# A change to a kernel

A Trainium2 kernel in Tile for eight cores. Each change is traced through the code before it is run; then its result is given, and at the end why.

## The inputs

From the reference program:

~~~python
D_MODEL = 1024
BATCH = 1
SEQ = 256
DEPTH = 2
N_RET_HEADS = 4
RET_QK_DIM = D_MODEL // N_RET_HEADS
RET_V_DIM = 2 * RET_QK_DIM
RET_QK_TOTAL = N_RET_HEADS * RET_QK_DIM
RET_V_TOTAL = N_RET_HEADS * RET_V_DIM
RET_IN_WIDTH = 2 * RET_QK_TOTAL + 2 * RET_V_TOTAL
RET_CHUNK = 128
ROPE_BASE = 10000.0
POOL_WINDOWS = (2, 4, 8, 16)
POOL_GROUPS = len(POOL_WINDOWS)
POOL_GROUP_WIDTH = D_MODEL // POOL_GROUPS
D_FF = ((8 * D_MODEL // 3 + 255) // 256) * 256
N_EXPERTS = 8
TOP_K = 2
D_FF_EXPERT = 7 * D_MODEL // 2
MOE_BLOCK = 256
N_MOD = 6
EPS = 1e-6
N_A = (DEPTH + 1) // 2
N_B = DEPTH // 2
kernel_name = 'hybrid_retention_pool_moe_adaln'
_drawn_inputs = setup_float32
def setup_float32(seed: int = 0) -> dict:
    key = jax.random.key(0)
    ks = jax.random.split(key, 24)
    f32 = jnp.float32
    nrm = lambda k, shape, s: jax.random.normal(k, shape, f32) * s
    D = D_MODEL
    return {
        'x': nrm(ks[0], (BATCH, SEQ, D), 1.0),
        'c': nrm(ks[1], (BATCH, D), 1.0),
        'ada_w': nrm(ks[2], (DEPTH, D, N_MOD * D), 0.5 * D ** -0.5),
        'ada_b': nrm(ks[3], (DEPTH, N_MOD * D), 0.01),
        'norm_gain': 1.0 + nrm(ks[4], (DEPTH, 2, D), 0.05),
        'ret_w_in': nrm(ks[5], (N_A, D, RET_IN_WIDTH), D ** -0.5),
        'ret_gn_gain': 1.0 + nrm(ks[6], (N_A, RET_V_TOTAL), 0.05),
        'ret_w_out': nrm(ks[7], (N_A, RET_V_TOTAL, D), RET_V_TOTAL ** -0.5),
        'ffn_w_gate': nrm(ks[8], (N_A, D, D_FF), D ** -0.5),
        'ffn_w_up': nrm(ks[9], (N_A, D, D_FF), D ** -0.5),
        'ffn_w_down': nrm(ks[10], (N_A, D_FF, D), D_FF ** -0.5),
        'pool_w': nrm(ks[11], (N_B, POOL_GROUPS, POOL_GROUP_WIDTH, POOL_GROUP_WIDTH), POOL_GROUP_WIDTH ** -0.5),
        'pool_b': nrm(ks[12], (N_B, POOL_GROUPS, POOL_GROUP_WIDTH), 0.01),
        'pool_scale': 1.0 + nrm(ks[13], (N_B, D), 0.1),
        'moe_router': nrm(ks[14], (N_B, D, N_EXPERTS), D ** -0.5),
        'moe_w_gate': nrm(ks[15], (N_B, N_EXPERTS, D, D_FF_EXPERT), D ** -0.5),
        'moe_w_up': nrm(ks[16], (N_B, N_EXPERTS, D, D_FF_EXPERT), D ** -0.5),
        'moe_w_down': nrm(ks[17], (N_B, N_EXPERTS, D_FF_EXPERT, D), D_FF_EXPERT ** -0.5),
        'final_norm_gain': 1.0 + nrm(ks[18], (D,), 0.05),
    }
def setup_float32(seed=0):
    import zlib
    import numpy as np
    out = dict(_drawn_inputs(seed))
    spreads = {}
    factors = {'ada_b': 3.062, 'ret_gn_gain': 5.315, 'pool_b': 23.048, 'pool_scale': 2.676}
    for name, (base, spread) in spreads.items():
        noise = np.random.default_rng([zlib.crc32(name.encode()), seed]).standard_normal(out[name].shape)
        drawn = base * np.exp(spread * noise) if base else spread * noise
        out[name] = __import__('jax').numpy.asarray(drawn.astype(out[name].dtype))
    for name, factor in factors.items():
        out[name] = (out[name] * factor).astype(out[name].dtype)
    return out
def setup_inputs():
    return {k: jnp.asarray(v).astype(jnp.bfloat16) for k, v in setup_float32(0).items()}
~~~

## The kernel

This version passes the check below. Parts that the changes do not touch are left out, as marked.

~~~python
import numpy as np
import ml_dtypes
import concourse.bass as bass
from concourse import mybir
from concourse.replica_groups import get_cc_xor_peer_info
A8 = ("core_a", "core_b", "hbm")
BF = mybir.dt.bfloat16
F32 = mybir.dt.float32
ALU = mybir.AluOpType
ACT = mybir.ActivationFunctionType
AX = mybir.AxisListType
G8 = [list(range(8))]
EPS = 1e-6
def input_shard_spec():
    return {
        "ret_gn_gain": (None, A8),
        "ret_w_out": (None, A8, None),
        "ffn_w_gate": (None, None, A8),
        "ffn_w_up": (None, None, A8),
        "ffn_w_down": (None, A8, None),
        "pool_w": (None, ("core_a", "core_b"), None, "hbm"),
        "pool_b": (None, ("core_a", "core_b"), "hbm"),
# ... lines 23 to 28 left out
def _consts():
    bf = ml_dtypes.bfloat16
    half = 128
# ... lines 32 to 34 left out
    ident = np.eye(128)
    lstrict = np.triu(np.ones((128, 128)), 1)
    iota = np.tile(np.arange(240)[None, :], (128, 1))
    sel = np.full((128, 4), -1.0)
    for p in range(128):
        sel[p, 0] = 112 + 4 * (p % 16)
        sel[p, 1 + (p // 16) % 2] = 64 + 4 * (p % 16) + (p // 16) // 2
    qsum = np.zeros((128, 128))
# ... lines 43 to 53 left out
        lg = np.log1p(-(2.0 ** (-5.0 - h)))
# ... lines 55 to 66 left out
    f = lambda a: np.ascontiguousarray(a.astype(bf))
    return dict(a=f(shared_a), b=f(shared_b), c=f(shared_c), dec=f(dec), band=f(band),
                oh=np.ascontiguousarray(oh.astype(np.float32)))
def kernel(tc, ins, outs):
    E = mybir.EngineType
    with tc.manual_schedule(engines={E.PE, E.Activation, E.DVE, E.Pool, E.SP}):
        _kernel(tc, ins, outs)
def _kernel(tc, ins, outs):
    nc = tc.nc
    E = mybir.EngineType
    C = _consts()
    T = {k: nc.inline_tensor(v, name="cst_" + k) for k, v in C.items()}
    SYNC = mybir.DependencyInfo(mybir.DependencyClass.Sync, mybir.DependencyReason.DATA)
    with (tc.sbuf_pool(name="main", bufs=1) as P, tc.sbuf_pool(name="wts", bufs=18) as W,
          tc.psum_pool(name="ps", bufs=5) as PS):
        def blk():
            return W.tile([128, 4096], BF, tag="w8", name="w8")
        held, turn = [], [0]
        def bank(dtype=F32):
            if held:
                assert dtype == F32
                turn[0] += 1
                return held[turn[0] % len(held)]
            return PS.tile([128, 512 if dtype == F32 else 1024], dtype, tag="b", name="bk")
        def mm(out, l, r, start, stop):
            nc.tensor.matmul(out, lhsT=l, rhs=r, start=start, stop=stop)
        def tl(shape, dt, name, tag=None, bufs=None):
            if tag is None:
                return P.tile(shape, dt, name=name)
            return P.tile(shape, dt, tag=tag, bufs=bufs, name=name)
        def t1(shape, dt, name):
            return tl(shape, dt, name, "t1", 10)
        def t2(shape, dt, name):
            return tl(shape, dt, name, "t2", 4)
        def th(shape, dt, name):
            return tl(shape, dt, name, "thb", 6)
        V, A, G = nc.vector, nc.scalar, nc.gpsimd
        c8 = tl([8, 128], BF, "c8")
        A.dma_start(out=c8[:], in_=ins["c"].rearrange("o (a f) -> (o a) f", a=8))
        ident = tl([128, 128], BF, "ident")
        A.dma_start(out=ident[:], in_=T["a"][:, :])
        rows = tl([128, 128], BF, "rows")
        G.dma_start(out=rows[0:96], in_=ins["ada_b"].rearrange("l (m f) -> (l m) f", f=128))
        G.dma_start(out=rows[96:128], in_=ins["norm_gain"].rearrange("l j (s f) -> (l j s) f", f=128))
        stream = []
        lim = [4 * 256]
        def sload(out, in_):
            i = nc.sync.dma_start(out=out, in_=in_)
            kb = 2 * int(np.prod(out.shape)) // 1024
            stream.append((i, kb))
            tot = 0
            for n in range(len(stream) - 1, -1, -1):
                tot += stream[n][1]
                if tot > lim[0] and n < len(stream) - 1:
                    tc.add_manual_dep(i.ins, stream[n][0].ins.name, SYNC, reason="stream depth")
                    break
            return i
        def part_(t, o, n, **kw):
            v = t[:, o:o + n]
            return v.rearrange("p (a f) -> p a f", **kw) if kw else v
        def kload(dst, src, pieces):
            n = dst.shape[1]
            st = n // pieces
            for i in range(pieces):
                sload(dst[:, i * st:(i + 1) * st], src[:, i * st:(i + 1) * st])
        adv = [ins["ada_w"][l].rearrange("(kc p) f -> p kc f", p=128) for l in range(2)]
        BX = blk()
# ... lines 134 to 156 left out
        BB = blk()
        aB = part_(BB, 0, 4096, a=8)
        kload(aB, adv[0][:, :, bass.ds(pid * 512 + 2048, 512)], 4)
        BC, BD = blk(), blk()
# ... lines 161 to 188 left out
        lstrict, qsum, iota240, sel = cc_[:, 0:128], cc_[:, 128:256], cc_[:, 256:496], cc_[:, 496:500]
        iota = iota240[:, 0:128]
        zsel = tl([128, 240], BF, "zsel")
        x3w = tl([128, 2, 192], BF, "x3w")
        qsf = tl([128, 128], F32, "qsf")
        WG = ins["moe_w_gate"][0, 0].rearrange("(kc p) f -> p kc f", p=128)
        WU = ins["moe_w_up"][0, 0].rearrange("(kc p) f -> p kc f", p=128)
        WD = ins["moe_w_down"][0, 0].rearrange("(b p) f -> p b f", p=128)
        NG = 7
        moe_w = []
        def load_moe(g):
            if g < NG - 1:
                moe_w.append(tuple(part_(blk(), 0, 4096, a=a) for a in (8, 8, 4)))
            tg, tu, td = moe_w[g]
            if g < 3:
                kload(tg, WG[:, :, g * 512:g * 512 + 512], 8)
                kload(tu, WU[:, :, g * 512:g * 512 + 512], 8)
                for b in range(4):
                    for h in range(2):
                        sload(td[:, b, h * 512:h * 512 + 512], WD[:, g * 4 + b, h * 512:h * 512 + 512])
            else:
                kload(tg, WG[:, :, g * 512:g * 512 + 512], 4)
                kload(tu, WU[:, :, g * 512:g * 512 + 512], 4)
                if g < NG - 1:
                    kload(td, WD[:, g * 4:g * 4 + 4, :], 4)
                else:
                    for b in (0, 2):
                        sload(td[:, b:b + 2, 0:512], WD[:, g * 4 + b:g * 4 + b + 2, 0:512])
                    for q in (2, 3):
                        sload(td[:, :, q * 256:q * 256 + 256], WD[:, g * 4:g * 4 + 4, q * 256:q * 256 + 256])
# ... lines 219 to 221 left out
        G.dma_start(out=rows2[0:2], in_=ins["ret_gn_gain"].rearrange("o (b f) -> (o b) f", b=2))
        G.dma_start(out=rows2[2:3], in_=ins["pool_b"].rearrange("o g f -> (o g) f"))
        G.dma_start(out=rows2[3:4], in_=ins["pool_scale"][:, :])
        zz = tl([128, 512], BF, "zz")
        V.memset(zz[:], 0.0)
        ones = tl([128, 128], BF, "ones")
# ... lines 228 to 234 left out
        by = [PS.tile([128, 512], F32, tag=f"by{i}", bufs=1, name=f"by{i}") for i in range(3)]
        wm = by[2]
        def warm(n):
            for _ in range(n):
                mm(wm[:], zz[:, 0:128], zz[:], True, True)
        def table(f):
            A.activation(dmy[:], epst[:], f)
        def exchange(items, sems=1):
            outs_ = [it[0] for it in items]
            with tc.collective(replica_groups=G8, shared_outs=outs_, sems=sems) as cc:
                tot = [0] * sems
                dst = [[] for _ in range(sems)]
                for it in items:
                    d, s_, kind, pat = it[:4]
                    k = it[4] if len(it) > 4 else 0
                    tot[k] += cc.remote_dma_broadcast_einops(d, s_, remote_sem=cc.sems[k], **{kind: pat})
                    dst[k].append(d)
                for k in range(sems):
                    cc.wait_inc(cc.sems[k], tot[k], acquire=dst[k])
# ... lines 254 to 261 left out
        V.tensor_copy(out=ccol[:], in_=tp[:, 0:8])
# ... lines 263 to 265 left out
        V.tensor_copy(out=cols[:, 0:128], in_=tp2[:, 0:128])
# ... lines 267 to 270 left out
        def mod_mm(ws, name):
            pm = bank()
            i = 0
            for w in ws:
                for b in range(w.shape[2] // 128):
                    for kc in range(8):
                        mm(pm[:, i:i + 1], w[:, kc, b * 128:b * 128 + 128], ccol[:, kc:kc + 1], kc == 0, kc == 7)
                    i += 1
            t = tl([128, i], F32, name)
            V.tensor_copy(out=t[:], in_=pm[:, 0:i])
            r = tl([128, 8, i], F32, name + "r")
            return t, r
        def mod_finish(r, c0, n):
            V.tensor_add(out=modf[:, c0:c0 + 8 * n], in0=r[:].rearrange("p r j -> p (r j)"), in1=cols[:, c0:c0 + 8 * n])
            m0, m1 = c0 // 8, c0 // 8 + n
            V.tensor_copy(out=own[:, m0:m1], in_=mods[:, m0:m1, bass.ds(pidv, 1)].rearrange("p m o -> p (m o)"))
        def acol(l, m, gi, name):
            a = tl([128, 8], F32, name)
            V.scalar_tensor_tensor(out=a[:], in0=mods[:, l * 6 + m], scalar=1.0,
                                   in1=cols[:, 96 + gi * 8:104 + gi * 8], op0=ALU.add, op1=ALU.mult)
            return a
        def pick(a, name):
            o = tl([128, 1], F32, name)
            V.tensor_copy(out=o[:], in_=a[:, bass.ds(pidv, 1)])
            return o
        pidg = nc.gpsimd.partition_id()
        G.tensor_copy(out=xin[:], in_=xf[:, :, bass.ds(pidg * 128, 128)])
# ... lines 298 to 301 left out
        V.scalar_tensor_tensor(out=sqx[:, 0, 512:1024], in0=xf[:, 0, 512:1024], scalar=1.0, in1=xf[:, 0, 512:1024], op0=ALU.mult, op1=ALU.mult,
                               accum_out=ssh[:, 0:1])
        A.activation(sqx[:, 1, 0:512], xf[:, 1, 0:512], ACT.Square, accum_out=ssq[:, 1:2])
        V.scalar_tensor_tensor(out=sqx[:, 1, 512:1024], in0=xf[:, 1, 512:1024], scalar=1.0, in1=xf[:, 1, 512:1024], op0=ALU.mult, op1=ALU.mult,
                               accum_out=ssh[:, 1:2])
        V.tensor_add(out=ssq[:], in0=ssq[:], in1=ssh[:])
# ... lines 308 to 322 left out
        for kc in range(8):
# ... lines 324 to 352 left out
        def vg(c, o):
            for kc in range(8):
                mm(bv[c][:, o:o + 256], hn[:, kc, c * 128:c * 128 + 128], wvg[:, kc, o:o + 256], kc == 0, kc == 7)
            if o:
                A.activation(sg[:, c], bv[c][:, 256:512], ACT.Silu)
            else:
                V.tensor_copy(out=vs[:, c], in_=bv[c][:, 0:256])
# ... lines 360 to 367 left out
        V.tensor_mul(out=pt[:, 0:256], in0=bs[:, 0:256], in1=dec[:, 0:256])
        V.tensor_mul(out=pt[:, 256:384], in0=bs[:, 256:384], in1=dec[:, 256:384])
# ... lines 370 to 387 left out
        V.tensor_copy(out=cols[:, 128:132], in_=tpx[:, 0:4])
# ... lines 389 to 392 left out
        V.tensor_copy(out=x0[:], in_=tp3[:, 0:256])
        warm(9)
        gsu = tl([128, 4], F32, "gsu")
        V.tensor_add(out=gsu[:], in0=gsr[:, bass.ds(slot0, 1), :].rearrange("p o f -> p (o f)"),
                     in1=gsr[:, bass.ds(slot0 + 1, 1), :].rearrange("p o f -> p (o f)"))
        gm2 = tl([128, 2], F32, "gm2")
        V.scalar_tensor_tensor(out=gm2[:], in0=gsu[:, 0:2], scalar=1.0 / 512 / 512, in1=gsu[:, 0:2], op0=ALU.mult, op1=ALU.mult)
        gva = tl([128, 2], F32, "gva")
        V.scalar_tensor_tensor(out=gva[:], in0=gsu[:, 2:4], scalar=1.0 / 512, in1=gm2[:], op0=ALU.mult, op1=ALU.subtract)
        V.tensor_scalar(out=gva[:], in0=gva[:], scalar1=0.0, scalar2=None, op0=ALU.max)
# ... lines 403 to 405 left out
        V.scalar_tensor_tensor(out=gnb[:], in0=gsu[:, 0:2], scalar=-1.0 / 512, in1=grs[:], op0=ALU.mult, op1=ALU.mult)
        on = t1([128, 2, 256], BF, "on")
# ... lines 408 to 410 left out
        V.tensor_scalar(out=on[:, 0], in0=bo[0][:, 0:256], scalar1=grs[:, 0:1], scalar2=gnb[:, 0:1], op0=ALU.mult, op1=ALU.add)
# ... lines 412 to 416 left out
        V.tensor_scalar(out=y[:, 0], in0=by_[0][:, 0:256], scalar1=cols[:, 128:129], scalar2=None, op0=ALU.mult)
# ... lines 418 to 422 left out
        V.tensor_scalar(out=x0a[:], in0=x0[:], scalar1=a2o[:], scalar2=None, op0=ALU.mult)
        ga2 = tl([128, 1], F32, "ga2")
        V.tensor_mul(out=ga2[:], in0=own[:, 2:3], in1=a2o[:])
        ub1 = tl([128, 258], BF, "ub1")
        V.tensor_copy(out=ub1[:, 256:258], in_=own[:, 3:4].broadcast_to([128, 2]))
        def proj_rs(chunks, tag, extra=[], sems=1, mid=None):
            part = tl([128, 8, 256], BF, "pa" + tag, "part", 1)
            rec = tl([128, 8, 256], BF, "re" + tag, "rec", 1)
            n = len(chunks)
            def seg(bb, b, i0, i1):
                for i in range(i0, i1):
                    mm(bb[:, 0:256], chunks[i][0][:, b * 128:b * 128 + 128], chunks[i][1], i == 0, i == n - 1)
# ... lines 435 to 452 left out
        FB = ((0, 128), (128, 128), (256, 96))
        mm1 = {}
        def mid_o():
            mm1["t"] = mod_mm([aC, aD], "mC")
            warm(3)
        bb = proj_rs([(wo[:, 0], y[:, 0]), (wo[:, 1], y[:, 1])], "o", mid=mid_o)
        mC, mCr = mm1["t"]
        def residual_send(bb, g, ga, xo, xa, ub, w, tag, extra=[], pair=False):
            xn = tl([128, 256], F32, "x" + tag, "x", 3)
            warm(5)
# ... lines 463 to 487 left out
        def rstd_cols(sr, tag):
            sm = tl([128, 2], F32, "sm" + tag)
            V.tensor_reduce(out=sm[:], in_=sr[:].rearrange("p r f -> p f r"), axis=AX.X, op=ALU.add)
            rs = tl([128, 2], F32, "rs" + tag)
            A.activation(rs[:], sm[:], ACT.Abs_reciprocal_sqrt, bias=epst[:], scale=1.0 / 1024)
            return rs
        def row_bc(cols_, n, out, eng):
            bb = bank()
            for i in range(n):
                dg = th([128, 128], BF, "dg")
                V.tensor_scalar(out=dg[:], in0=ident[:], scalar1=cols_[:, i:i + 1], scalar2=None, op0=ALU.mult)
                mm(bb[:, i * 128:i * 128 + 128], ones[:], dg[:], True, True)
            eng(out=out, in_=bb[:, 0:n * 128])
# ... lines 501 to 568 left out
        bb = proj_rs([(fd[:, 0], act[:, 0]), (fd[:, 1], act[:, 1]), (fd[0:96, 2], act[0:96, 2])], "f", mid=mid_f)
# ... lines 570 to 572 left out
        V.tensor_scalar(out=x2b[:], in0=x2[:], scalar1=st3["gb"][:], scalar2=None, op0=ALU.add)
# ... lines 574 to 584 left out
        V.tensor_scalar(out=zt[:, 0:128], in0=bz[0][:, 0:128], scalar1=rs3[:, 0:1], scalar2=None, op0=ALU.mult)
# ... lines 586 to 605 left out
        V.tensor_copy(out=stt[:, 0:16], in_=bl[:, 0:16])
        V.tensor_copy(out=utx[:, 2:4], in_=x3t)
        str_ = tl([128, 8, 26], F32, "str_")
        h4 = tl([128, 8, 2, 128], BF, "h4", "hn", 1)
# ... lines 610 to 617 left out
        g2bc = tl([128, 1024], F32, "g2bc", "ur", 1)
# ... lines 619 to 622 left out
        V.tensor_reduce(out=sm[:], in_=str_[:].rearrange("p r f -> p f r"), axis=AX.X, op=ALU.add)
# ... lines 624 to 626 left out
        lg = tl([128, 2, 8], F32, "lg")
        mx = tl([128, 2, 8], F32, "mx")
        for c in range(2):
            V.scalar_tensor_tensor(out=lg[:, c], in0=sm[:, c * 8:c * 8 + 8], scalar=rs4[:, c:c + 1], in1=sm[:, 18:26],
                                   op0=ALU.mult, op1=ALU.add)
        for c in range(2):
            V.max(out=mx[:, c], in_=lg[:, c])
        le = lg[:, :, bass.ds(pidv, 1)].rearrange("p c o -> p (c o)")
        maskb = tl([128, 2], BF, "maskb")
        V.tensor_tensor(out=maskb[:], in0=le, in1=mx[:, :, 1], op=ALU.is_ge)
        bp_ = bank()
        mm(bp_[:, 0:1], lstrict, maskb[:, 0:1], True, True)
        mm(bp_[:, 1:2], lstrict, maskb[:, 1:2], True, False)
        mm(bp_[:, 1:2], ones[:], maskb[:, 0:1], False, True)
        posm = tl([128, 2], F32, "posm")
        big = tl([128, 2], F32, "big")
        V.tensor_scalar(out=big[:], in0=maskb[:], scalar1=-1000.0, scalar2=1000.0, op0=ALU.mult, op1=ALU.add)
        V.tensor_add(out=posm[:], in0=bp_[:, 0:2], in1=big[:])
        Gr = th([128, 2, 128], BF, "Gr")
        for c in range(2):
            V.tensor_scalar(out=Gr[:, c], in0=iota, scalar1=posm[:, c:c + 1], scalar2=rs4[:, c:c + 1],
                            op0=ALU.is_equal, op1=ALU.mult)
        warm(1)
        bh = [bank() for _ in range(4)]
        he = tl([128, 8, 128], BF, "he", "he", 1)
        for r in range(8):
            src = bh[r // 2][:, (r % 2) * 128:(r % 2) * 128 + 128]
            for c in range(2):
                mm(src, h4[:, r, c, :], Gr[:, c], c == 0, c == 1)
        for r in (0, 2, 1, 3, 4, 6, 5, 7):
            src = bh[r // 2][:, (r % 2) * 128:(r % 2) * 128 + 128]
            if (r // 2) % 2 == 0:
                V.tensor_scalar(out=he[:, r], in0=src, scalar1=mods[:, 9, r:r + 1], scalar2=None, op0=ALU.add)
            else:
                A.activation(he[:, r], src, ACT.Identity, bias=mods[:, 9, r:r + 1])
        mall = tl([128, 2, 8], BF, "mall")
        for c in range(2):
            V.tensor_scalar(out=mall[:, c], in0=lg[:, c], scalar1=mx[:, c, 1:2], scalar2=None, op0=ALU.is_ge)
        def choose_arm():
            bcn = bank()
            for c in range(2):
                mm(bcn[0:1, 0:8], ones[:, 0:1], mall[:, c], c == 0, c == 1)
            most = tl([1, 5], F32, "most")
            V.tensor_reduce(out=most[:, 0:1], in_=bcn[0:1, 0:8], axis=AX.X, op=ALU.max)
            V.tensor_scalar(out=most[:, 1:2], in0=most[:, 0:1], scalar1=10.5, scalar2=None, op0=ALU.is_ge)
            for i, lim_ in enumerate((128.5, 160.5)):
                V.scalar_tensor_tensor(out=most[:, 2 + i:3 + i], in0=most[:, 0:1], scalar=lim_, in1=most[:, 1 + i:2 + i], op0=ALU.is_ge, op1=ALU.add)
            cnt = tl([1, 1], mybir.dt.int32, "cnt")
            V.scalar_tensor_tensor(out=cnt[:], in0=most[:, 0:1], scalar=192.5, in1=most[:, 3:4], op0=ALU.is_ge, op1=ALU.add)
            return cnt
        df = tl([128, 2], F32, "df")
        V.tensor_sub(out=df[:], in0=mx[:, :, 0], in1=mx[:, :, 1])
        tnh = tl([128, 2], F32, "tnh")
        A.activation(tnh[:], df[:], ACT.Tanh, scale=0.5)
        ist = tl([128, 2], F32, "ist")
        V.tensor_tensor(out=ist[:], in0=le, in1=mx[:, :, 0], op=ALU.is_ge)
        V.tensor_scalar(out=ist[:], in0=ist[:], scalar1=1.0, scalar2=-0.5, op0=ALU.mult, op1=ALU.add)
        gt = tl([128, 2], F32, "gt")
        V.tensor_mul(out=gt[:], in0=ist[:], in1=tnh[:])
        V.tensor_scalar(out=gt[:], in0=gt[:], scalar1=0.5, scalar2=None, op0=ALU.add)
        Gg = th([128, 2, 128], BF, "Gg")
        for c in range(2):
            V.tensor_scalar(out=Gg[:, c], in0=iota, scalar1=posm[:, c:c + 1], scalar2=gt[:, c:c + 1],
                            op0=ALU.is_equal, op1=ALU.mult)
        SEG = ((0, 512), (512, 256), (768, 256))
        acs = {}
        GT = tl([128, 2, 128], BF, "GT")
        fgb = t1([128, 256], BF, "fgb")
        def down(g, C=128, bs=range(4)):
            ac, td = acs[g], moe_w[g][2]
            for b in bs:
                st_, sp_ = (g == 0 and b == 0), (g == NG - 1 and b == 3)
                for bb, (o, n) in zip(by, SEG):
                    mm(bb[0:C, 0:n], ac[:, b * C:b * C + C], td[:, b, o:o + n], st_, sp_)
        def gate_up(g, C=128, mid=None):
            tg, tu, td = moe_w[g]
            bgt, but = bank(), bank()
            sl = t2([128, 512], F32, "sl")
            ac = tl([128, 512], BF, "ac", *(("ac", 3) if g != 1 else ("acl", 1)))
            late = g >= 3
            for bb, w in ((bgt, tg), (but, tu)):
                if late:
                    for kc in range(8):
                        for b in range(4):
                            mm(bb[:, b * C:b * C + C], w[:, kc, b * 128:b * 128 + 128], he[:, kc, 0:C], kc == 0 and b == 0, kc == 7 and b == 3)
                        if kc == 3 and w is tg and g < NG - 1:
                            down(g - 1, C if g > 2 else 128)
                        if kc == 1 and w is tg and g == NG - 1:
                            down(g - 1, C, (0, 1))
                    if g == NG - 1 and w is tu:
                        down(g - 1, C, (2, 3))
                else:
                    for b in range(4):
                        for kc in range(8):
                            mm(bb[:, b * C:b * C + C], w[:, kc, b * 128:b * 128 + 128], he[:, kc, 0:C], kc == 0, kc == 7)
                    if mid and w is tg:
                        mid()
                    if g > 0 and w is tg:
                        down(g - 1, C if g > 2 else 128)
                if w is tg:
                    A.activation(sl[:, 0:4 * C], bgt[:, 0:4 * C], ACT.Silu)
            for hf in range(2):
                hs = slice(hf * 2 * C, hf * 2 * C + 2 * C)
                V.tensor_mul(out=ac[:, hs], in0=sl[:, hs], in1=but[:, hs])
            acs[g] = ac
        arm_in = {}
        def count_arms():
            arm_in["cnt"] = choose_arm()
        def load_arm():
            cnt = arm_in["cnt"]
            cntv = nc.values_load(cnt[0:1, 0:1], engines=[E.PE, E.Activation, E.DVE, E.Pool, E.SP], min_val=0, max_val=4)
            arm_in["ovd"] = {e: cntv for e in (E.PE, E.Activation, E.DVE, E.Pool, E.SP)}
            tc.switch_hint(arm_in["ovd"], 5, "ovf")
        for g in range(2):
            gate_up(g, mid=(count_arms, load_arm)[g])
            if g == 1:
                btg = bank(BF)
                for c in range(2):
                    nc.tensor.transpose(btg[:, c * 128:c * 128 + 128], Gg[:, c], ident[:])
                V.tensor_copy(out=GT[:].rearrange("p c f -> p (c f)"), in_=btg[:, 0:256])
            if g == 1:
                V.tensor_copy(out=qsf[:], in_=qsum)
                self_ = tl([128, 4], F32, "self")
                V.tensor_copy(out=self_[:], in_=sel)
                V.tensor_scalar(out=zsel[:], in0=iota240, scalar1=self_[:, 0:1], scalar2=None, op0=ALU.is_equal)
                for h in range(2):
                    V.tensor_scalar(out=x3w[:, h], in0=iota240[:, 0:192], scalar1=self_[:, 1 + h:2 + h], scalar2=None, op0=ALU.is_equal)
                G.dma_start(out=fgb[:], in_=ins["final_norm_gain"].rearrange("(o q f) -> o q f", o=1, q=4).broadcast_to([32, 4, 256]))
        part = tl([128, 2, 1024], BF, "partm", "part", 1)
        rec = tl([128, 2, 1024], BF, "recm", "rec", 1)
        def groups(C):
            for g in range(2, NG):
                gate_up(g, C)
                if g == 3:
                    load_moe(NG - 1)
            ac, td = acs[NG - 1], moe_w[NG - 1][2]
            ys = t2([128, 1024], BF, "ys")
            def last_down(i):
                o, n = SEG[i]
                for b in range(4):
                    mm(by[i][0:C, 0:n], ac[:, b * C:b * C + C], td[:, b, o:o + n], False, b == 3)
                for q in range(o, o + n, 256):
                    V.tensor_mul(out=ys[:, q:q + 256], in0=by[i][:, q - o:q - o + 256], in1=g2bc[:, q:q + 256])
            def last_scatter(q):
                for c in range(2):
                    bb = bank()
                    mm(bb[:, 0:256], GT[:, c], ys[:, q * 256:q * 256 + 256], True, True)
                    if c == 0 or q == 1:
                        A.copy(out=part[:, c, q * 256:q * 256 + 256], in_=bb[:, 0:256])
                    else:
                        V.tensor_copy(out=part[:, c, q * 256:q * 256 + 256], in_=bb[:, 0:256])
            last_down(0)
            last_down(1)
            last_scatter(0)
            last_scatter(1)
            last_down(2)
            last_scatter(2)
            last_scatter(3)
        def groups_over(X):
            K = 128 + X
            hx = rec[:].rearrange("p c f -> p (c f)")[:, 0:8 * K].rearrange("p (r k) -> p r k", r=8)
            pos2 = tl([128, 2], F32, "pos2", "pos2", 1)
            V.tensor_scalar(out=pos2[:], in0=posm[:], scalar1=-float(128), scalar2=None, op0=ALU.add)
            G2 = th([128, 2, 128], BF, "G2")
            G2g = th([128, 2, 128], BF, "G2g")
            GT2 = th([128, 2, 128], BF, "GT2")
            for c in range(2):
                V.tensor_scalar(out=G2[:, c, 0:X], in0=iota[:, 0:X], scalar1=pos2[:, c:c + 1], scalar2=rs4[:, c:c + 1],
                                op0=ALU.is_equal, op1=ALU.mult)
            per = 512 // X
            for r in range(8):
                if r % per == 0:
                    bb = bank()
                o = bb[:, (r % per) * X:(r % per) * X + X]
                for c in range(2):
                    mm(o, h4[:, r, c, :], G2[:, c, 0:X], c == 0, c == 1)
                if r % 2:
                    V.tensor_scalar(out=hx[:, r, 128:K], in0=o, scalar1=mods[:, 9, r:r + 1], scalar2=None, op0=ALU.add)
                else:
                    A.activation(hx[:, r, 128:K], o, ACT.Identity, bias=mods[:, 9, r:r + 1])
            A.copy(out=hx[:, :, 0:128], in_=he[:])
            hold = held.pop() if X == 128 else None
            half = 256 // X
            lastf = (half - 1, 2 * half - 1, 7)
            def yt_(f):
                if f // half < 2:
                    return by[1 + f // half][:, 256 + (f % half) * X:256 + (f % half) * X + X]
                f -= 2 * half
                return hold[:, f * X:f * X + X]
            def down_over(g, acx):
                td = moe_w[g][2]
                for f in range(8):
                    for b in range(4):
                        mm(yt_(f), td[:, b, f * 128:f * 128 + 128], acx(b), X == 128 and g == 0 and f == 4 and b == 0, g == NG - 1 and b == 3 and f in lastf)
            for g in range(2):
                bgt, but = bank(), bank()
                for bb, w in ((bgt, moe_w[g][0]), (but, moe_w[g][1])):
                    for b in range(4):
                        for kc in range(8):
                            mm(bb[:, b * X:b * X + X], w[:, kc, b * 128:b * 128 + 128], hx[:, kc, 128:K], kc == 0, kc == 7)
                sl = t2([128, 512], F32, "slx")
                A.activation(sl[:, 0:4 * X], bgt[:, 0:4 * X], ACT.Silu)
                V.tensor_mul(out=part[:, g, 0:4 * X], in0=sl[:, 0:4 * X], in1=but[:, 0:4 * X])
            for c in range(2):
                V.tensor_scalar(out=G2g[:, c, 0:X], in0=iota[:, 0:X], scalar1=pos2[:, c:c + 1], scalar2=gt[:, c:c + 1],
                                op0=ALU.is_equal, op1=ALU.mult)
            bb = bank()
            for c in range(2):
                mm(bb[0:X, c * 128:c * 128 + 128], G2g[:, c, 0:X], ident[:], True, True)
            V.tensor_copy(out=GT2[0:X].rearrange("p c f -> p (c f)"), in_=bb[0:X, 0:256])
            for g in range(2):
                down_over(g, lambda b: part[:, g, b * X:b * X + X])
            nb = 512 // K
            def downs(g):
                if g == 1:
                    down(1)
                    return
                ac = part[:, g % 2, 0:4 * K].rearrange("p (b k) -> p b k", b=4)
                for b in range(4):
                    for bb, (o, n) in zip(by, SEG):
                        mm(bb[:, 0:n], ac[:, b, 0:128], moe_w[g][2][:, b, o:o + n], False, g == NG - 1 and b == 3 and o == 0)
                down_over(g, lambda b: ac[:, b, 128:K])
            for g in range(2, NG):
                if nb == 3:
                    b0, b1, b2 = bank(), bank(), bank()
                    place = ([b0[:, i * K:i * K + K] for i in range(3)] + [b1[:, 0:K]],
                             [b2[:, i * K:i * K + K] for i in range(3)] + [b1[:, K:2 * K]])
                    pieces = [(b0[:, 0:3 * K], b2[:, 0:3 * K], 0, 3 * K), (b1[:, 0:K], b1[:, K:2 * K], 3 * K, K)]
                else:
                    bs_ = [bank() for _ in range(4)]
                    place = [[bs_[2 * z + i // 2][:, (i % 2) * K:(i % 2) * K + K] for i in range(4)] for z in range(2)]
                    pieces = [(bs_[i][:, 0:2 * K], bs_[2 + i][:, 0:2 * K], i * 2 * K, 2 * K) for i in range(2)]
                for z in range(2):
                    for b in range(4):
                        for kc in range(8):
                            mm(place[z][b], moe_w[g][z][:, kc, b * 128:b * 128 + 128], hx[:, kc, :], kc == 0, kc == 7)
                    if z == 0:
                        downs(g - 1)
                for pg, pu, o, n in pieces:
                    sl = t2([128, 512], F32, "slx")
                    A.activation(sl[:, 0:n], pg, ACT.Silu)
                    V.tensor_mul(out=part[:, g % 2, o:o + n], in0=sl[:, 0:n], in1=pu)
                if g == 3:
                    load_moe(NG - 1)
# ... lines 871 to 892 left out
        def combine():
            exchange(srec, sems=2)
            table(ACT.Abs_reciprocal_sqrt)
            bx = bank()
            for c in range(2):
                for hf in range(2):
                    o = 64 - c * 64
                    mm(bx[:, hf * 128:hf * 128 + 128], x3w[:, hf, o:o + 128], xr[:, c, :], c == 0 and hf == 0, False)
            for q in range(4):
                for c in range(2):
                    o = 112 - (c * 64 + q)
                    mm(bx[:, 0:256], zsel[:, o:o + 128], rec[:, c, q * 256:q * 256 + 256], False, c == 1 and q == 3)
            fsq = t1([128, 256], F32, "fsq")
            fss = tl([128, 1], F32, "fss", "fss", 1)
            A.activation(fsq[:], bx[:, 0:256], ACT.Square, accum_out=fss[:])
            bf2 = bank()
            mm(bf2[:, 0:1], qsf[:], fss[:], True, True)
            frs = tl([128, 1], F32, "frs", "frs", 1)
            A.activation(frs[:], bf2[:, 0:1], ACT.Abs_reciprocal_sqrt, bias=epst[:], scale=1.0 / 1024)
            fo = pw[:].rearrange("p c f -> p (c f)")
            V.scalar_tensor_tensor(out=fo, in0=bx[:, 0:256], scalar=frs[:], in1=fgb[:], op0=ALU.mult, op1=ALU.mult)
            exchange([(fr[c * 64:c * 64 + 64], fo[c * 64:c * 64 + 64], "repeat", "R p f -> S p R f", c) for c in range(2)], sems=2)
        moe_w.append(moe_w[2])
        sent = list(stream)
        for arm in tc.Switch(arm_in["ovd"], 5, "ovf"):
            stream[:] = sent
            held.clear()
            if arm < 2:
                groups(112 if arm == 0 else 128)
            else:
                held.extend([bank() for _ in range(5)])
                groups_over((32, 64, 128)[arm - 2])
            combine()
        ov = outs[0][0].rearrange("(c r a) (q f) -> c (a q) r f", c=2, r=8, q=4)
# ... lines 927 to 929 left out
~~~

## The check

Each version is built for the chip and then run in the instruction-level simulator with its race detector on. The run must end, and the outputs must be finite and agree with the reference within bounds. A version can fail by a data race, a semaphore race, a deadlock, NaN or inf, wrong values, a read of memory that it has not written, or a refusal by the build. The simulator fills memory that was never written with NaN and refuses most reads of bytes that still belong to an earlier tile. Tile gives a tile its slot at its first write; tiles of one tag take their slots in the order in which the code first writes them, while other ready work may be reordered; a deadlock over slots is found when the kernel is built. The race detector takes semaphore waits and drains, with what follows from them, as order. Queue order serves between TensorE's matmuls and transposes, except in the row-tile case below; on another engine it does not order a compute instruction's write after an earlier compute instruction's read, whatever the distance. It also counts as data races, when nothing orders them, two engines on one PSUM bank and 32-partition quadrant, reads included; two matmuls from different row tiles of one tiling mode into one bank and quadrant; and two Pool instructions in which different Q7 cores both read or both write the same 16 partitions, the cores being counted from each operand's start partition. A wait on an engine's compute instruction covers its earlier compute instructions. Most reads of SBUF or PSUM bytes last written under another tensor's name are refused, padding included.

## Change 1, to the kernel above

~~~diff
--- before.py
+++ after.py
@@ -86,7 +86,7 @@
             if held:
                 assert dtype == F32
                 turn[0] += 1
-                return held[turn[0] % len(held)]
+                return held[(turn[0] - 1) % len(held)]
             return PS.tile([128, 512 if dtype == F32 else 1024], dtype, tag="b", name="bk")
         def mm(out, l, r, start, stop):
             nc.tensor.matmul(out, lhsT=l, rhs=r, start=start, stop=stop)
@@ -646,34 +646,41 @@
         for c in range(2):
             V.tensor_scalar(out=Gr[:, c], in0=iota, scalar1=posm[:, c:c + 1], scalar2=rs4[:, c:c + 1],
                             op0=ALU.is_equal, op1=ALU.mult)
+        mall = tl([128, 2, 8], BF, "mall")
+        for c in range(2):
+            V.tensor_scalar(out=mall[:, c], in0=lg[:, c], scalar1=mx[:, c, 1:2], scalar2=None, op0=ALU.is_ge)
         warm(1)
+        bcn = bank()
         bh = [bank() for _ in range(4)]
         he = tl([128, 8, 128], BF, "he", "he", 1)
         for r in range(8):
             src = bh[r // 2][:, (r % 2) * 128:(r % 2) * 128 + 128]
             for c in range(2):
                 mm(src, h4[:, r, c, :], Gr[:, c], c == 0, c == 1)
+        for c in range(2):
+            mm(bcn[0:1, 0:8], ones[:, 0:1], mall[:, c], c == 0, c == 1)
         for r in (0, 2, 1, 3, 4, 6, 5, 7):
             src = bh[r // 2][:, (r % 2) * 128:(r % 2) * 128 + 128]
             if (r // 2) % 2 == 0:
                 V.tensor_scalar(out=he[:, r], in0=src, scalar1=mods[:, 9, r:r + 1], scalar2=None, op0=ALU.add)
             else:
                 A.activation(he[:, r], src, ACT.Identity, bias=mods[:, 9, r:r + 1])
-        mall = tl([128, 2, 8], BF, "mall")
-        for c in range(2):
-            V.tensor_scalar(out=mall[:, c], in0=lg[:, c], scalar1=mx[:, c, 1:2], scalar2=None, op0=ALU.is_ge)
         def choose_arm():
-            bcn = bank()
-            for c in range(2):
-                mm(bcn[0:1, 0:8], ones[:, 0:1], mall[:, c], c == 0, c == 1)
             most = tl([1, 5], F32, "most")
             V.tensor_reduce(out=most[:, 0:1], in_=bcn[0:1, 0:8], axis=AX.X, op=ALU.max)
-            V.tensor_scalar(out=most[:, 1:2], in0=most[:, 0:1], scalar1=10.5, scalar2=None, op0=ALU.is_ge)
+            V.tensor_scalar(out=most[:, 1:2], in0=most[:, 0:1], scalar1=112.5, scalar2=None, op0=ALU.is_ge)
             for i, lim_ in enumerate((128.5, 160.5)):
                 V.scalar_tensor_tensor(out=most[:, 2 + i:3 + i], in0=most[:, 0:1], scalar=lim_, in1=most[:, 1 + i:2 + i], op0=ALU.is_ge, op1=ALU.add)
             cnt = tl([1, 1], mybir.dt.int32, "cnt")
             V.scalar_tensor_tensor(out=cnt[:], in0=most[:, 0:1], scalar=192.5, in1=most[:, 3:4], op0=ALU.is_ge, op1=ALU.add)
             return cnt
+        cnt = choose_arm()
+        bg0 = bank()
+        for b in range(4):
+            for kc in range(8):
+                mm(bg0[:, b * 128:b * 128 + 128], moe_w[0][0][:, kc, b * 128:b * 128 + 128], he[:, kc], kc == 0, kc == 7)
+        cntv = nc.values_load(cnt[0:1, 0:1], engines=[E.PE, E.Activation, E.DVE, E.Pool, E.SP], min_val=0, max_val=4)
+        ovd = {e: cntv for e in (E.PE, E.Activation, E.DVE, E.Pool, E.SP)}
         df = tl([128, 2], F32, "df")
         V.tensor_sub(out=df[:], in0=mx[:, :, 0], in1=mx[:, :, 1])
         tnh = tl([128, 2], F32, "tnh")
@@ -698,11 +705,11 @@
                 st_, sp_ = (g == 0 and b == 0), (g == NG - 1 and b == 3)
                 for bb, (o, n) in zip(by, SEG):
                     mm(bb[0:C, 0:n], ac[:, b * C:b * C + C], td[:, b, o:o + n], st_, sp_)
-        def gate_up(g, C=128, mid=None):
+        def gate_up(g, C):
             tg, tu, td = moe_w[g]
-            bgt, but = bank(), bank()
+            bgt, but = bg0 if g == 0 else bank(), bank()
             sl = t2([128, 512], F32, "sl")
-            ac = tl([128, 512], BF, "ac", *(("ac", 3) if g != 1 else ("acl", 1)))
+            ac = tl([128, 512], BF, "ac", "ac", 3)
             late = g >= 3
             for bb, w in ((bgt, tg), (but, tu)):
                 if late:
@@ -710,53 +717,45 @@
                         for b in range(4):
                             mm(bb[:, b * C:b * C + C], w[:, kc, b * 128:b * 128 + 128], he[:, kc, 0:C], kc == 0 and b == 0, kc == 7 and b == 3)
                         if kc == 3 and w is tg and g < NG - 1:
-                            down(g - 1, C if g > 2 else 128)
+                            down(g - 1, C)
                         if kc == 1 and w is tg and g == NG - 1:
                             down(g - 1, C, (0, 1))
                     if g == NG - 1 and w is tu:
                         down(g - 1, C, (2, 3))
-                else:
+                elif g > 0 or w is tu:
                     for b in range(4):
                         for kc in range(8):
                             mm(bb[:, b * C:b * C + C], w[:, kc, b * 128:b * 128 + 128], he[:, kc, 0:C], kc == 0, kc == 7)
-                    if mid and w is tg:
-                        mid()
                     if g > 0 and w is tg:
-                        down(g - 1, C if g > 2 else 128)
+                        down(g - 1, C)
                 if w is tg:
-                    A.activation(sl[:, 0:4 * C], bgt[:, 0:4 * C], ACT.Silu)
+                    if g == 0:
+                        A.activation(sl[:, 0:4 * C].rearrange("p (b k) -> p b k", b=4), bgt[:].rearrange("p (b k) -> p b k", b=4)[:, :, 0:C], ACT.Silu)
+                    else:
+                        A.activation(sl[:, 0:4 * C], bgt[:, 0:4 * C], ACT.Silu)
             for hf in range(2):
                 hs = slice(hf * 2 * C, hf * 2 * C + 2 * C)
                 V.tensor_mul(out=ac[:, hs], in0=sl[:, hs], in1=but[:, hs])
             acs[g] = ac
-        arm_in = {}
-        def count_arms():
-            arm_in["cnt"] = choose_arm()
-        def load_arm():
-            cnt = arm_in["cnt"]
-            cntv = nc.values_load(cnt[0:1, 0:1], engines=[E.PE, E.Activation, E.DVE, E.Pool, E.SP], min_val=0, max_val=4)
-            arm_in["ovd"] = {e: cntv for e in (E.PE, E.Activation, E.DVE, E.Pool, E.SP)}
-            tc.switch_hint(arm_in["ovd"], 5, "ovf")
-        for g in range(2):
-            gate_up(g, mid=(count_arms, load_arm)[g])
-            if g == 1:
-                btg = bank(BF)
-                for c in range(2):
-                    nc.tensor.transpose(btg[:, c * 128:c * 128 + 128], Gg[:, c], ident[:])
-                V.tensor_copy(out=GT[:].rearrange("p c f -> p (c f)"), in_=btg[:, 0:256])
-            if g == 1:
-                V.tensor_copy(out=qsf[:], in_=qsum)
-                self_ = tl([128, 4], F32, "self")
-                V.tensor_copy(out=self_[:], in_=sel)
-                V.tensor_scalar(out=zsel[:], in0=iota240, scalar1=self_[:, 0:1], scalar2=None, op0=ALU.is_equal)
-                for h in range(2):
-                    V.tensor_scalar(out=x3w[:, h], in0=iota240[:, 0:192], scalar1=self_[:, 1 + h:2 + h], scalar2=None, op0=ALU.is_equal)
-                G.dma_start(out=fgb[:], in_=ins["final_norm_gain"].rearrange("(o q f) -> o q f", o=1, q=4).broadcast_to([32, 4, 256]))
+        qsf_in = tl([128, 4], F32, "self")
+        def prep():
+            bb = bank()
+            for c in range(2):
+                mm(bb[:, c * 128:c * 128 + 128], Gg[:, c], ident[:], True, True)
+            V.tensor_copy(out=GT[:].rearrange("p c f -> p (c f)"), in_=bb[:, 0:256])
+            V.tensor_copy(out=qsf[:], in_=qsum)
+            V.tensor_copy(out=qsf_in[:], in_=sel)
+            V.tensor_scalar(out=zsel[:], in0=iota240, scalar1=qsf_in[:, 0:1], scalar2=None, op0=ALU.is_equal)
+            for h in range(2):
+                V.tensor_scalar(out=x3w[:, h], in0=iota240[:, 0:192], scalar1=qsf_in[:, 1 + h:2 + h], scalar2=None, op0=ALU.is_equal)
+        G.dma_start(out=fgb[:], in_=ins["final_norm_gain"].rearrange("(o q f) -> o q f", o=1, q=4).broadcast_to([32, 4, 256]))
         part = tl([128, 2, 1024], BF, "partm", "part", 1)
         rec = tl([128, 2, 1024], BF, "recm", "rec", 1)
         def groups(C):
-            for g in range(2, NG):
+            for g in range(NG):
                 gate_up(g, C)
+                if g == 1:
+                    prep()
                 if g == 3:
                     load_moe(NG - 1)
             ac, td = acs[NG - 1], moe_w[NG - 1][2]
@@ -785,28 +784,30 @@
         def groups_over(X):
             K = 128 + X
             hx = rec[:].rearrange("p c f -> p (c f)")[:, 0:8 * K].rearrange("p (r k) -> p r k", r=8)
+            G2g = th([128, 2, 128], BF, "G2g")
+            GT2 = th([128, 2, 128], BF, "GT2")
+            hold = held.pop(0) if X == 128 else None
             pos2 = tl([128, 2], F32, "pos2", "pos2", 1)
             V.tensor_scalar(out=pos2[:], in0=posm[:], scalar1=-float(128), scalar2=None, op0=ALU.add)
             G2 = th([128, 2, 128], BF, "G2")
-            G2g = th([128, 2, 128], BF, "G2g")
-            GT2 = th([128, 2, 128], BF, "GT2")
             for c in range(2):
                 V.tensor_scalar(out=G2[:, c, 0:X], in0=iota[:, 0:X], scalar1=pos2[:, c:c + 1], scalar2=rs4[:, c:c + 1],
                                 op0=ALU.is_equal, op1=ALU.mult)
-            per = 512 // X
+            bum, bgx, bux = bank(), bank(), bank()
+            for b in range(4):
+                for kc in range(8):
+                    mm(bum[:, b * 128:b * 128 + 128], moe_w[0][1][:, kc, b * 128:b * 128 + 128], he[:, kc], kc == 0, kc == 7)
             for r in range(8):
-                if r % per == 0:
-                    bb = bank()
-                o = bb[:, (r % per) * X:(r % per) * X + X]
                 for c in range(2):
-                    mm(o, h4[:, r, c, :], G2[:, c, 0:X], c == 0, c == 1)
-                if r % 2:
+                    mm((bgx, bux)[r // 4][:, (r % 4) * X:(r % 4) * X + X], h4[:, r, c, :], G2[:, c, 0:X], c == 0, c == 1)
+            for r in range(8):
+                o = (bgx, bux)[r // 4][:, (r % 4) * X:(r % 4) * X + X]
+                if r < 4:
                     V.tensor_scalar(out=hx[:, r, 128:K], in0=o, scalar1=mods[:, 9, r:r + 1], scalar2=None, op0=ALU.add)
                 else:
                     A.activation(hx[:, r, 128:K], o, ACT.Identity, bias=mods[:, 9, r:r + 1])
             A.copy(out=hx[:, :, 0:128], in_=he[:])
-            hold = held.pop() if X == 128 else None
-            half = 256 // X
+            half = min(4, 256 // X)
             lastf = (half - 1, 2 * half - 1, 7)
             def yt_(f):
                 if f // half < 2:
@@ -818,15 +819,17 @@
                 for f in range(8):
                     for b in range(4):
                         mm(yt_(f), td[:, b, f * 128:f * 128 + 128], acx(b), X == 128 and g == 0 and f == 4 and b == 0, g == NG - 1 and b == 3 and f in lastf)
-            for g in range(2):
-                bgt, but = bank(), bank()
-                for bb, w in ((bgt, moe_w[g][0]), (but, moe_w[g][1])):
-                    for b in range(4):
-                        for kc in range(8):
-                            mm(bb[:, b * X:b * X + X], w[:, kc, b * 128:b * 128 + 128], hx[:, kc, 128:K], kc == 0, kc == 7)
+            for bb, w in ((bgx, moe_w[0][0]), (bux, moe_w[0][1])):
+                for b in range(4):
+                    for kc in range(8):
+                        mm(bb[:, b * X:b * X + X], w[:, kc, b * 128:b * 128 + 128], hx[:, kc, 128:K], kc == 0, kc == 7)
+            p0 = part[:, 0, 0:4 * K].rearrange("p (b k) -> p b k", b=4)
+            for pg, pu, o, n in ((bg0, bum, 0, 128), (bgx, bux, 128, X)):
                 sl = t2([128, 512], F32, "slx")
-                A.activation(sl[:, 0:4 * X], bgt[:, 0:4 * X], ACT.Silu)
-                V.tensor_mul(out=part[:, g, 0:4 * X], in0=sl[:, 0:4 * X], in1=but[:, 0:4 * X])
+                A.activation(sl[:, 0:4 * n], pg[:, 0:4 * n], ACT.Silu)
+                V.tensor_mul(out=p0[:, :, o:o + n], in0=sl[:, 0:4 * n].rearrange("p (b k) -> p b k", b=4),
+                             in1=pu[:, 0:4 * n].rearrange("p (b k) -> p b k", b=4))
+            prep()
             for c in range(2):
                 V.tensor_scalar(out=G2g[:, c, 0:X], in0=iota[:, 0:X], scalar1=pos2[:, c:c + 1], scalar2=gt[:, c:c + 1],
                                 op0=ALU.is_equal, op1=ALU.mult)
@@ -834,19 +837,14 @@
             for c in range(2):
                 mm(bb[0:X, c * 128:c * 128 + 128], G2g[:, c, 0:X], ident[:], True, True)
             V.tensor_copy(out=GT2[0:X].rearrange("p c f -> p (c f)"), in_=bb[0:X, 0:256])
-            for g in range(2):
-                down_over(g, lambda b: part[:, g, b * X:b * X + X])
             nb = 512 // K
             def downs(g):
-                if g == 1:
-                    down(1)
-                    return
                 ac = part[:, g % 2, 0:4 * K].rearrange("p (b k) -> p b k", b=4)
                 for b in range(4):
                     for bb, (o, n) in zip(by, SEG):
-                        mm(bb[:, 0:n], ac[:, b, 0:128], moe_w[g][2][:, b, o:o + n], False, g == NG - 1 and b == 3 and o == 0)
+                        mm(bb[:, 0:n], ac[:, b, 0:128], moe_w[g][2][:, b, o:o + n], g == 0 and b == 0, g == NG - 1 and b == 3 and o == 0)
                 down_over(g, lambda b: ac[:, b, 128:K])
-            for g in range(2, NG):
+            for g in range(1, NG):
                 if nb == 3:
                     b0, b1, b2 = bank(), bank(), bank()
                     place = ([b0[:, i * K:i * K + K] for i in range(3)] + [b1[:, 0:K]],
@@ -914,13 +912,14 @@
             exchange([(fr[c * 64:c * 64 + 64], fo[c * 64:c * 64 + 64], "repeat", "R p f -> S p R f", c) for c in range(2)], sems=2)
         moe_w.append(moe_w[2])
         sent = list(stream)
-        for arm in tc.Switch(arm_in["ovd"], 5, "ovf"):
+        for arm in tc.Switch(ovd, 5):
             stream[:] = sent
             held.clear()
+            held.extend([bank() for _ in range(4)] + [bg0])
+            turn[0] = 0
             if arm < 2:
                 groups(112 if arm == 0 else 128)
             else:
-                held.extend([bank() for _ in range(5)])
                 groups_over((32, 64, 128)[arm - 2])
             combine()
         ov = outs[0][0].rearrange("(c r a) (q f) -> c (a q) r f", c=2, r=8, q=4)
~~~

### Trace

1. Hunks in order.
 - `bank()`: the held index becomes `(turn[0] - 1) % len(held)`.
 - `mall` moves ahead of the `he` gather. `bcn` (tag b) becomes a tile written after `bh`. The first threshold goes from 10.5 to 112.5.
 - `bg0` (tag b) takes group 0's gate product. `values_load` moves up, and `switch_hint` goes.
 - `gate_up`: g=0 uses `bg0`, `down` always takes C, and tag "acl" goes.
 - `prep()` builds GT, qsf, zsel and x3w inside an arm. The `fgb` DMA moves outside any loop.
 - `groups` starts at g=0.
 - `groups_over`: new banks bum, bgx, bux; `half` is capped at 4; group 0 is computed at width K; the main loop starts at g=1.
 - Every arm now fills `held` with four new tiles plus `bg0`, and sets `turn[0] = 0`.

2. PSUM slots before the Switch. The three `by` banks plus five of tag b make eight. First writes run bh0..bh3, then `bcn`. `bp_` needs its slot back for that; its reader is `V.tensor_add(out=posm...)`, earlier on DVE, and Gr depends on posm. `bg0` is sixth and takes a slot after `bh` reads finish. Its matmuls need all of `he`, so those reads come earlier anyway. `bcn` is read by `tensor_reduce` in `choose_arm`, before anything that depends on `bg0`. No cycle.

3. Are the bcn operands ready? `mall` comes from lg and mx on DVE, both earlier. `mm(bcn[0:1, 0:8], ones[:, 0:1], mall[:, c], ...)` accumulates two halves: start on c=0, stop on c=1. The bank is its own, so no `start` of `bh` clears its bits. Closed.

4. Arm choice. cnt is the number of thresholds 112.5, 128.5, 160.5, 192.5 reached, so 0..4, within `max_val=4`. With at most 112 tokens the arm is 0, positions are 0..111, and C=112 drops none. 113..128 gives arm 1; 129..160 gives X=32; and so on. Previously 10.5 kept arm 0 away: eight experts share 512 choices, so the maximum is at least 64. Arm 0 becomes reachable now.

5. Rotation in arms 0 and 1, held = [n0,n1,n2,n3,bg0]. At g=0, `bgt, but = bg0 if g == 0 else bank(), bank()` parses as the pair (bg0, n0). g=1 takes n1, n2; prep n3; g=2 bg0, n0; g=3 n1, n2; g=6 n2, n3. `bg0` is rewritten at g=2, after its Silu at g=0. Both accesses are on one tile, so Tile orders the write after the read. `bank()` is asked only for F32 here, since prep uses `mm` with ident instead of a BF transpose, so the assert holds.

6. Group 0 at C=112. `bg0` holds four blocks of 128 columns; the Silu reads `bg0[:]` as (4,128)[:, :, 0:112] into `sl[:, 0:448]` as (4,112). `but` is written at b*112 with `he[:, kc, 0:C]`. `ac` then has stride 112, which `down(0, 112)` reads. The layouts agree. The former `C if g > 2 else 128` matched the old 128-wide ac of groups 0 and 1, which no longer exist.

7. Which by partitions are read in arm 0? `down` writes `bb[0:C, 0:n]`, rows 0..111, but `V.tensor_mul(out=ys[:, q:q + 256], in0=by[i][:, ...])` reads rows 0..127. Before, down(0) and down(1) with 128 wrote all rows. Now rows 112..127 hold whatever `by` held earlier. A matmul sets bits for the whole quadrant but leaves the inactive rows' data untouched, as the Trainium skill's PSUM page states. For `by[2]`, `warm` wrote all 128 rows and 512 columns with zeros. For `by[0]` and `by[1]` the printed lines show no earlier write; many early bank lists (`bv`, `bs`, `bo`) are defined in left-out lines. If they were used at full height, the values are finite and GT rows 112..127 are zero, so the product is zero. If never written, NaN enters ys, and 0·NaN spreads through `mm(bb[:, 0:256], GT[:, c], ys...)`. This stays open, and applies only in arm 0.

8. Does arm 0 run? Mean load is 64 tokens per expert. A bias through the shift, about 0.3 of the logit spread, puts the largest near 100, with wide uncertainty. Either arm 0 or arm 1 is plausible. Arm 1 has C=128 and writes all rows.

9. `groups_over`, X=128. held.pop(0) leaves [n1,n2,n3,bg0], hold=n0. bum=n1, bgx=n2, bux=n3. prep takes index 3, bg0, after the Silu of `(bg0, bum, 0, 128)`. The GT2 bank is n1, after bum was multiplied. X=32 or 64: bum n0, bgx n1, bux n2, prep n3, GT2 bg0. No live bank is lost.

10. bgx and bux first hold the overflow gather: bgx drained by DVE (r<4), bux by ACT, then both overwritten by group 0's X columns from `hx[:, kc, 128:K]`. 4·X is at most 512 columns. The drain's reads and the gate matmuls' writes are on the same tiles, so Tile orders the drain first.

11. p0 layout: `part[:, 0, 0:4 * K]` as (4,K), columns 0:128 from bg0·bum and 128:K from bgx·bux. 4K is at most 1024. `downs(0)`, called at g=1, reads the same view. Its start flag `g == 0 and b == 0` clears the bits of all three by banks, then `down_over(0)` lands in by[1], by[2] columns 256 up with clear bits and overwrites. For X=128, hold's first matmul f=4, b=0 has start. For X=32, half=4 gives f 0..3 in by[1], 4..7 in by[2], lastf (3,7,7). A left-out part of `groups_over` reads these back, presumably through `yt_`; nothing printed contradicts it.

12. Tags. "ac" has 3 buffers; ac[g] is last read in gate_up(g+1) or last_down. "thb" first writes run Gr, Gg, G2, G2g, GT2; early creation of G2g and GT2 takes no slot. GT, qsf, zsel and x3w are written by `prep` in every arm before last_scatter or combine reads them.

13. Weights. `load_moe(NG - 1)` at g=3 overwrites moe_w[2] after `down(2)` or `downs(2)` was issued; Tile orders the write after those reads. The `stream` list is restored per arm. fgb's DMA precedes the Switch, and its reader is in combine.

14. combine: bx and bf2 are consecutive held tiles, hence different banks. `tc.Switch(ovd, 5)` drops the name along with its hint; ovd covers all five engines.

15. Weighing. No certain fault appears. The riskiest access is step 7's read of by rows 112..127 in arm 0; it needs both arm 0 and by[0] or by[1] unwritten before. The rest closes through tile dependencies and matching layouts. The forecast is a pass, with NaN from step 7 as the main alternative.

Verdict before the run: it passes the check (chance of passing: 62 in 100).

### Result

The version read memory that it had not written, or went out of bounds.

~~~text
concourse.bass_interp.WorkerFailure: Worker process crashed during simulation: 1 (exit code 1), 2 (exit code 1), 3 (exit code 1), 4 (exit code 1), 5 (exit code 1), 6 (exit code 1), 7 (exit code 1), 8 (exit code 1)
Worker 1 raised RuntimeError: Attempt to read data for psum tensor by0_246 (id: 1) accessed memory that's partially uninitialized
(The other workers' errors are in this exception's `raised`, and on stderr.)
~~~

## Trying a fix

Step 7 found it: by0_246 is `by[0]`, partially unwritten because arm 0 writes `by[i][0:C, 0:n]` with C=112 while the multiply into `ys` reads 128 rows. The multiply and the `GT`/`ys` contraction both have to stop at row C, since `ys` would otherwise keep unwritten rows.

~~~diff
--- before.py
+++ after.py
@@ -766,9 +766,9 @@
                     mm(by[i][0:C, 0:n], ac[:, b * C:b * C + C], td[:, b, o:o + n], False, b == 3)
                 for q in range(o, o + n, 256):
-                    V.tensor_mul(out=ys[:, q:q + 256], in0=by[i][:, q - o:q - o + 256], in1=g2bc[:, q:q + 256])
+                    V.tensor_mul(out=ys[0:C, q:q + 256], in0=by[i][0:C, q - o:q - o + 256], in1=g2bc[0:C, q:q + 256])
             def last_scatter(q):
                 for c in range(2):
                     bb = bank()
-                    mm(bb[:, 0:256], GT[:, c], ys[:, q * 256:q * 256 + 256], True, True)
+                    mm(bb[:, 0:256], GT[0:C, c], ys[0:C, q * 256:q * 256 + 256], True, True)
                     if c == 0 or q == 1:
                         A.copy(out=part[:, c, q * 256:q * 256 + 256], in_=bb[:, 0:256])
~~~

Every row of `by` and `ys` that is read is now written. Arm 0 means at most 112 tokens, so `GT` rows 112 to 127 are zero and dropping them leaves the sum unchanged; arm 1 keeps 128 rows. No tile or bank is added. The remaining risk is a later fault in arm 0 or in `combine`, which the crash hid, above all in the held bank rotation. That weighs little against matching layouts. Chance of passing: 83 in 100.

The patched version passed the check.

The pass bears the cause out. With C=128 the patched lines equal the old ones, so arm 0 is where the refused read lay. The patch cures the fault and gives up nothing of the change. "both have to stop at row C" is too strong: zeros written to all rows of `by[0]` and `by[1]` before the arms would serve too. Arms that these inputs did not take remain unproven, and the patched version was not run on a chip.

## Why change 1 failed

The rule that decides is the checker's refusal of unwritten reads. Before the change `C if g > 2 else 128` made groups 0 and 1 write all rows, and the first threshold kept arm 0 out of reach. On a chip, by the Trainium skill's PSUM page, data persists and a matmul leaves inactive rows untouched, so stale finite values times zero vanish, while stale NaN or inf would spread. Harm depends on what was left there.

The trace in hindsight. Step 7 found the exact read but left it open: "If they were used at full height, the values are finite". That assumed `bv`, `bs` or `bo` might lie in `by[0]`. The printed lines show `by` as its own tiles, tags `by0` to `by2`, and the only printed full-height writer before the arms is `warm`, on `by[2]`. Step 6 is right that `else 128` matched the old `ac`, but did not weigh that it also fixed how many rows were written.

Steps 7 and 15 named NaN as the outcome; the simulator refused the read before any value spread. Step 15 called the read the riskiest access but still put a pass ahead of it, so "No certain fault appears" rested on an unverified writer. Step 8 left open whether arm 0 runs; the runs settle that it does, since the patched version differs from the failing one in that arm alone.

To carry over. When a change narrows the rows that matmuls write to a PSUM tile, or makes a narrower arm reachable, compare the written rows with those each reader names; zero weights downstream do not make an unwritten read acceptable to the checker.
